# A change to a kernel

A Trainium2 kernel in Tile. Each change is traced through the code before it is run; then its result is given, and at the end why.

## The inputs

From the reference program:

~~~python
D_MODEL = 1024
BATCH = 1
SEQ = 128
DEPTH = 2
DEC_BATCH = 1
DEC_SEQ = 1024
PAST_LEN = 128
GRID_W = 64
N_EVEN = (DEPTH + 1) // 2
N_ODD = DEPTH // 2
HEAD_DIM = 64
ATTN_WIDTH = D_MODEL // 2
N_Q_HEADS = ATTN_WIDTH // HEAD_DIM
N_KV_HEADS = N_Q_HEADS // 4
Q_PER_KV = N_Q_HEADS // N_KV_HEADS
KV_WIDTH = N_KV_HEADS * HEAD_DIM
CONV_WIDTH = D_MODEL - ATTN_WIDTH
WINDOW = 128
BLOCK = 128
ROPE_BASE = 10000.0
ROPE_FREQS = HEAD_DIM // 4
ATTN_SCALE = HEAD_DIM ** -0.5
NEG = -1e30
POOL_WIDTH = D_MODEL
POOL_SIZES = (2, 4, 8, 16)
N_POOL_GROUPS = len(POOL_SIZES)
POOL_GROUP = POOL_WIDTH // N_POOL_GROUPS
EPS = 1e-6
EVEN_SIZES = (CONV_WIDTH, CONV_WIDTH, CONV_WIDTH, CONV_WIDTH, ATTN_WIDTH, KV_WIDTH, KV_WIDTH, ATTN_WIDTH)
EVEN_IN = sum(EVEN_SIZES)
EVEN_SPLITS = tuple(int(s) for s in np.cumsum(EVEN_SIZES)[:-1])
ODD_IN = 2 * POOL_WIDTH
kernel_name = "hybrid_diffusion_prefix_conv_swa_pool_step"
_first_inputs = setup_inputs
_narrow_inputs = setup_inputs
~~~

The reference program's inputs, by name, type and shape:

~~~text
x_prompt: float32 [1, 128, 1024]
x_sample: float32 [1, 1024, 1024]
cache_k: float32 [1, 1, 128, 2, 64]
cache_v: float32 [1, 1, 128, 2, 64]
c: float32 [1, 1024]
c_ctx: float32 [1024]
ada_w_e: float32 [1, 1024, 3072]
ada_b_e: float32 [1, 3072]
norm_g_e: float32 [1, 1024]
w_in_e: float32 [1, 1024, 3328]
conv_w: float32 [1, 3, 512]
conv_b: float32 [1, 512]
q_norm_g: float32 [1, 64]
k_norm_g: float32 [1, 64]
sink: float32 [1, 8]
w_out_e: float32 [1, 1024, 1024]
ada_w_o: float32 [1, 1024, 3072]
ada_b_o: float32 [1, 3072]
norm_g_o: float32 [1, 1024]
w_in_o: float32 [1, 1024, 2048]
pool_w: float32 [1, 4, 256, 256]
pool_scale: float32 [1, 1024]
w_out_o: float32 [1, 1024, 1024]
~~~

## The kernel

This version passes the check below. Parts that the changes do not touch are left out, as marked.

~~~python
from contextlib import ExitStack
import numpy as np
import concourse.bass as bass
import concourse.tile as tile
from concourse import mybir
from concourse._compat import with_exitstack
F32 = mybir.dt.float32
F32R = mybir.dt.float32r
AF = mybir.ActivationFunctionType
ALU = mybir.AluOpType
AX = mybir.AxisListType
PSUM = bass.MemoryType.PSUM
DRAM = bass.MemoryType.DRAM
P = 128
D = 1024
KT = D // P
NT = 9
CH = 384
NCH = 3
TOK = NT * P
NB = 8
EPS = 1e-6
NEG = -1e30
R_BE, R_GE, R_BO, R_GO, R_CW, R_CB, R_PS, R_END = 0, 24, 32, 56, 64, 76, 80, 88
U0, U1, UW = 8, 152, 1184
def f32(ap):
    return ap.bitcast(F32)
class Clock:
    def __init__(self):
        self.t, self.q, self.every = 0, {}, []
    def later(self, k, fn):
        self.q.setdefault(self.t + k, []).append(fn)
    def at(self, t, fn):
        self.q.setdefault(t, []).append(fn)
    def tick(self):
        self.t += 1
        for fn in self.q.pop(self.t, ()):
            fn()
        for fn in self.every:
            fn(self.t)
    def drain(self):
        while self.q:
            self.tick()
@with_exitstack
def trunk(ctx, tc, i, o):
    nc = tc.nc
    ctx.enter_context(tc.manual_schedule())
    S = ctx.enter_context(tc.tile_pool(name="S", bufs=1))
    ps = ctx.enter_context(tc.tile_pool(name="ps", bufs=1, space=PSUM))
    dram = ctx.enter_context(tc.tile_pool(name="dram", bufs=1, space=DRAM))
    V, A, T, G, Q = nc.vector, nc.scalar, nc.tensor, nc.gpsimd, nc.sync
    ck = Clock()
    later, tick = ck.later, ck.tick
    def acc(n=512):
        return ps.tile([P, n], F32, tag="acc", bufs=2, name="acc")
    def ptr(shape, dt=F32):
        return ps.tile(shape, dt, tag="tr", bufs=3, name="tr")
    def psc(n=512):
        return ps.tile([P, n], F32, tag="sc", bufs=2, name="sc")
    def po():
        return ps.tile([P, 512], F32, tag="o", bufs=1, name="po")
    def tt():
        return S.tile([P, 1024], F32, tag="t", bufs=2, name="t")
    def raw():
        return S.tile([P, 1024], F32, tag="raw", bufs=2, name="raw")
    def half_tile():
        return S.tile([P, 512], F32, tag="sg", bufs=2, name="sg")
    def wide():
        return S.tile([P, TOK], F32, tag="wide", bufs=1, name="wide")
    def split(hi, lo, src, eng=V):
        A.copy(hi, src)
        eng.tensor_tensor(out=lo, in0=src, in1=f32(hi), op=ALU.subtract)
    ident = S.tile([P, P], F32, name="ident")
    identr = S.tile([P, P], F32R, name="identr")
    ones2 = S.tile([P, 2], F32, name="ones2")
    onesr = S.tile([P, 2], F32R, name="onesr")
    mask = S.tile([P, 768], F32, name="mask")
    Lp = tc.tile_pool(name="L0", bufs=1, side="left")
    L = Lp.__enter__()
    rows = L.tile([P, P], F32, name="rows")
    crow = L.tile([16, P], F32, name="crow")
    colT = S.tile([P, R_END], F32, name="colT")
    bp1 = L.tile([P, 8], F32, name="bp1")
    gains = S.tile([P, 2, 64], F32, name="gains")
    sinkb = S.tile([P, 8], F32, name="sinkb")
    nsink = S.tile([P, 8], F32, name="nsink")
    epsc = S.tile([P, 1], F32, name="epsc")
    sc2 = S.tile([P, 2, KT], F32, name="sc2")
    c4 = L.tile([P, KT, 4], F32R, name="c4")
    ss = S.tile([P, 16], F32, name="ss")
    rstd = S.tile([P, 16], F32, name="rstd")
    sh_e = L.tile([P, KT, 2], F32, name="sh_e")
    s1_e = L.tile([P, KT, 2], F32, name="s1_e")
    sh_o = S.tile([P, KT, 2], F32, name="sh_o")
    s1_o = S.tile([P, KT, 2], F32, name="s1_o")
# ... lines 96 to 98 left out
    def load_rows(dst, r0, src):
        Q.dma_start(out=dst[r0:r0 + src.shape[0], :], in_=src)
    def vec(name):
        return i[name].rearrange("a (k p) -> (a k) p", p=P)
    load_rows(crow, 0, i["c_ctx"].rearrange("(k p) -> k p", p=P))
    load_rows(crow, 8, vec("c"))
    Q.dma_start(out=ident, in_=i["k_ident"])
    xs_dram, xp_dram = i["x_sample"][0], i["x_prompt"][0]
    def x_rows(src_p, src_s, t):
        return src_p if t == 0 else src_s[(t - 1) * P:t * P, :]
    def rsqrt(r, sq, scale, n, eng=G):
        m = S.tile([P, 10], F32, tag="nm_", bufs=2, name="nm_")[:, :n]
        eng.tensor_scalar(out=m, in0=sq, scalar1=scale, scalar2=EPS, op0=ALU.mult, op1=ALU.add)
        A.activation(r, sq, AF.Sqrt, scale=scale, bias=epsc)
        V.reciprocal(out=r, in_=r)
        eng.tensor_tensor(out=m, in0=m, in1=r, op=ALU.mult)
        eng.tensor_tensor(out=m, in0=m, in1=r, op=ALU.mult)
        eng.tensor_scalar(out=m, in0=m, scalar1=-0.5, scalar2=1.5, op0=ALU.mult, op1=ALU.add)
        eng.tensor_tensor(out=r, in0=r, in1=m, op=ALU.mult)
    def preload(fn):
        A.activation(ss[:, 15:16], epsc, fn)
    class Stream:
        def __init__(self, srcs, eng=G):
            self.eng = eng
            self.srcs, self.n_f, self.n_s, self.raws, self.w = srcs, 0, 0, {}, {}
            self.limit = len(srcs)
        def fetch(self, upto):
            while self.n_f < min(upto, self.limit):
                r = raw()
                src = self.srcs[self.n_f]
                v = r.rearrange("p (a b) -> p a b", a=src.shape[1])
                Q.dma_start(out=v, in_=src)
                self.raws[self.n_f] = v
                self.n_f += 1
        def split(self, upto, pieces=1, home=None, eng=None):
            while self.n_s < min(upto, self.limit):
                self.fetch(self.n_s + 1)
                r = self.raws.pop(self.n_s)
                pool, th, tl, bufs = home or (S, "hi", "lo", 2)
                wh = pool.tile(list(r.shape), F32R, tag=th, bufs=bufs, name="wh")
                wl = pool.tile(list(r.shape), F32R, tag=tl, bufs=bufs, name="wl")
                n = KT // pieces
                for k in range(0, KT, n):
                    split(wh[:, k:k + n], wl[:, k:k + n], r[:, k:k + n], eng or self.eng)
                self.w[self.n_s] = (wh, wl)
                self.n_s += 1
                self.fetch(self.n_s + 2)
        def start(self, k):
            self.split(k + 1)
            return self.w.pop(k)
    def wsrc(w, c0, n=P):
        return w[:, c0:c0 + n].rearrange("(k p) c -> p k c", p=P)
    def mm3(p, kt, lh, ll, rh, rl, first, last):
        T.matmul(p, lh, rh, start=first, stop=False)
        T.matmul(p, lh, rl, start=False, stop=False)
        T.matmul(p, ll, rh, start=False, stop=last)
    def zchunk(w, c, hh, hl, done):
        wh, wl = w
        p = acc(CH)
        sl = slice(c * CH, (c + 1) * CH)
        for kt in range(KT):
            mm3(p, kt, wh[:, kt, :], wl[:, kt, :], hh[:, kt, sl], hl[:, kt, sl], kt == 0, kt == KT - 1)
            if kt == KT - 1:
                later(2, lambda: done(c, p))
            if kt % 2 == 1:
                tick()
    def ztile(st, job, hh, hl, done, chunks=range(NCH)):
        w = st.start(job)
        later(3, lambda: st.split(job + 2))
        for c in chunks:
            zchunk(w, c, hh, hl, done)
    win = i["w_in_e"][0]
    C_BG, C_CG, C_XS, C_GA, C_Q, C_GB = 0, 512, 1024, 1536, 2048, 2816
    even_jobs = [("cg", 0), ("xs", 0), ("bg", 0)] + [("ga", j) for j in range(4)]
    even_jobs += [(part, j) for j in range(1, 4) for part in ("bg", "cg", "xs")] + [("gb", j) for j in range(4)]
    c0_of = {"bg": C_BG, "cg": C_CG, "xs": C_XS, "ga": C_GA, "gb": C_GB}
    st_e = Stream([wsrc(win, c0_of[part] + j * P) for part, j in even_jobs])
    X0 = S.tile([P, 4, 1024], F32, tag="y", bufs=2, name="X0")
    X1 = S.tile([P, 4, 1024], F32, tag="y", bufs=2, name="X1")
    X8 = tt()
    xt = [X0[:, k] for k in range(4)] + [X1[:, k] for k in range(4)] + [X8]
    hh = S.tile([P, KT, TOK], F32R, tag="hh", bufs=1, name="hh")
    hl = S.tile([P, KT, TOK], F32R, tag="hl", bufs=1, name="hl")
    wae = i["ada_w_e"][0]
    araw = {}
    def ada_load(kt):
        araw[kt] = L.tile([P, 2 * D], F32, tag="ar", bufs=3, name="ar")
        Q.dma_start(out=araw[kt], in_=wae[kt * P:(kt + 1) * P, 0:2 * D])
    def x_load(c):
        for t in range(3 * c, 3 * c + 3):
            Q.dma_start(out=xt[t], in_=x_rows(xp_dram, xs_dram, t))
    small = [(R_BE, vec("ada_b_e")), (R_GE, vec("norm_g_e")), (R_BO, vec("ada_b_o")), (R_GO, vec("norm_g_o")),
             (R_CW, i["conv_w"].rearrange("a w (k p) -> (a w k) p", p=P)), (R_CB, vec("conv_b")), (R_PS, vec("pool_scale"))]
    def small_load():
        if small:
            load_rows(rows, *small.pop(0))
# ... lines 195 to 207 left out
    def small_cols():
        pr = po()
        T.transpose(pr[:, :R_END], rows[:R_END, :], ident[:R_END, :R_END])
        V.tensor_copy(colT, pr[:, :R_END])
        V.tensor_scalar(out=bp1, in0=colT[:, R_BE + 8:R_BE + 16], scalar1=1.0, scalar2=None, op0=ALU.add)
    junk = tt()
    def square(t):
        A.activation(junk, xt[t], AF.Square, accum_out=ss[:, t:t + 1])
    def inv_rms(c, eng=G):
        t0 = 3 * c
        rsqrt(rstd[:, t0:t0 + 3], ss[:, t0:t0 + 3], 1.0 / D, 3, eng)
    def normed(t, act=False):
        if act:
            A.activation(xt[t], xt[t], AF.Copy, scale=rstd[:, t:t + 1])
        else:
            V.tensor_scalar(out=xt[t], in0=xt[t], scalar1=rstd[:, t:t + 1], scalar2=0.0, op0=ALU.mult, op1=ALU.add)
    ah, al = {}, {}
    def ada_split(kt):
        r = araw.pop(kt)
        for k in range(2):
            h_, l_ = (L.tile([P, D], F32R, tag=tag, bufs=3, name=tag) for tag in ("ah", "al"))
            n = D if kt < KT - 1 else 512
            for a in range(0, D, n):
                split(h_[:, a:a + n], l_[:, a:a + n], r[:, k * D + a:k * D + a + n], V)
            ah[kt, k], al[kt, k] = h_, l_
    pa = [acc(), acc(), psc(), psc()]
    def ada_mm(kt):
        for k in range(2):
            parts = [ah.pop((kt, k)), al.pop((kt, k))]
            jobs = [(c, n) for n in range(2) for c in range(2)] if kt < KT - 1 else [(c, n) for c in range(2) for n in range(2)]
            for c, n in jobs:
                T.matmul(pa[2 * k + c][:4, :], c4[:, kt, :], parts[n][:, c * 512:(c + 1) * 512],
                         start=(kt == 0 and n == 0), stop=(kt == KT - 1 and n == 1))
    def ada_cols():
        r = L.tile([4, 2 * D], F32, tag="ar", bufs=3, name="row")
# ... lines 243 to 251 left out
        m = L.tile([P, 2 * KT, 2], F32, name="m")
# ... lines 253 to 258 left out
    def x_T(c, kt):
        p = ptr([P, 3, P])
        for k in range(3):
            T.transpose(p[:, k, :], xt[3 * c + k][:, kt * P:(kt + 1) * P], ident)
        xps[c, kt] = p.rearrange("p a b -> p (a b)")
    xT0 = L.tile([P, KT, CH], F32, name="xT0")
    def keep(kt):
        p = xps.pop((0, kt))
        if kt % 2:
            V.tensor_copy(xT0[:, kt, :], p)
        else:
            A.copy(xT0[:, kt, :], p)
    hts = {}
    def modulate(c, kt):
        p = xT0[:, kt, :] if c == 0 else xps.pop((c, kt))
        ht = hts[c, kt] = L.tile([P, CH], F32, tag="ht", bufs=3, name="ht")
        for lo, hi, cond in (((0, P, 0), (P, CH, 1)) if c == 0 else ((0, CH, 1),)):
            s_, b_ = s1_e[:, kt, cond:cond + 1], sh_e[:, kt, cond:cond + 1]
            if c == 0 or kt % 2:
                V.tensor_scalar(out=ht[:, lo:hi], in0=p[:, lo:hi], scalar1=s_, scalar2=b_, op0=ALU.mult, op1=ALU.add)
            else:
                A.activation(ht[:, lo:hi], p[:, lo:hi], AF.Identity, scale=s_, bias=b_)
    def h_split(c, kt):
        cs = slice(c * CH, (c + 1) * CH)
        split(hh[:, kt, cs], hl[:, kt, cs], hts.pop((c, kt)), G if c else V)
# ... lines 284 to 313 left out
    def first_done(c):
        for n, fn in enumerate((conv_cg, conv_xs)):
            fn(0, c, a0[c][n])
    def first_tiles():
# ... lines 318 to 327 left out
        for n, (c, kt) in enumerate(order_0):
            if kt == 0:
                get = psc if c == 1 else acc
                a0[c] = [get(CH), get(CH)]
            sl = slice(c * CH, (c + 1) * CH)
            for z, (wh, wl) in zip(a0[c], w01):
                mm3(z, kt, wh[:, kt, :], wl[:, kt, :], hh[:, kt, sl], hl[:, kt, sl], kt == 0, kt == KT - 1)
            if kt == KT - 1:
                later(2, lambda c=c: first_done(c))
            if n + 3 < len(order_0) and order_0[n + 3][0] > 0:
                x_T(*order_0[n + 3])
            if n + 1 < len(order_0):
                h_split(*order_0[n + 1])
            if n + 2 < len(order_0):
                modulate(*order_0[n + 2])
            for f in extra.get(n, ()):
                f()
            tick()
    cv = {}
    def cs_(c):
        return slice(c * CH, (c + 1) * CH)
    def conv_cg(j, c, z):
        if c == 0:
            cv["p"] = wide()
        A.copy(cv["p"][:, cs_(c)], z)
# ... lines 353 to 358 left out
        def taps():
            for s0, s1 in ((0, P), (P, TOK)):
                for k, w in ((-1, w0_), (1, w2_)):
                    a, b = max(lo, s0, s0 - k), min(hi, s1, s1 - k)
                    if a < b:
                        V.scalar_tensor_tensor(out=d[:, a - lo:b - lo], in0=p[:, a + k:b + k], scalar=w, in1=d[:, a - lo:b - lo], op0=ALU.mult, op1=ALU.add)
            if j > 0:
                V.tensor_tensor(out=y[:, lo:hi], in0=y[:, lo:hi], in1=d, op=ALU.mult)
        later(1, taps)
    def conv_xs(j, c, z):
        p = cv["p"]
        V.tensor_tensor(out=p[:, cs_(c)], in0=z, in1=p[:, cs_(c)], op=ALU.mult)
        if c == NCH - 1:
            for k in range(NCH):
                later(1 + (3 if j < 3 else 1) * k, lambda k=k: conv_piece(j, k))
    def conv_bg(j, c, z):
        V.tensor_tensor(out=yc[:, j, cs_(c)], in0=z, in1=yc[:, j, cs_(c)], op=ALU.mult)
    def conv_ga(j, c, z):
        if j > 0:
            A.activation(yc[:, j, cs_(c)], z, AF.Silu)
            return
        sg = half_tile()[:, :CH]
        A.activation(sg, z, AF.Silu)
        V.tensor_tensor(out=yc[:, j, cs_(c)], in0=yc[:, j, cs_(c)], in1=sg, op=ALU.mult)
    first_tiles()
    Lp.__exit__(None, None, None)
    Q.dma_start(out=mask, in_=i["k_mask"])
    Q.dma_start(out=gains[:, 0, :], in_=i["q_norm_g"].to_broadcast([P, 64]))
    Q.dma_start(out=gains[:, 1, :], in_=i["k_norm_g"].to_broadcast([P, 64]))
    Q.dma_start(out=sinkb, in_=i["sink"].to_broadcast([P, 8]))
    V.tensor_scalar(out=nsink, in0=sinkb, scalar1=-1.0, scalar2=None, op0=ALU.mult)
    class AdaSums:
        def __init__(self, groups, get, bufs, get_s, rows, get_b, apart):
            self.get, self.bufs, self.get_s, self.rows, self.loads, self.steps, self.aw = get, bufs, get_s, rows, [], [], {}
            self.get_b, self.b = get_b, {}
            for n, (src, third, half, bias, dst) in enumerate(groups):
# ... lines 395 to 408 left out
        def fetch(self, upto):
            while self.n_l < min(upto, len(self.loads)):
                n, kt, src = self.loads[self.n_l]
                w = self.get().rearrange("p (r c) -> p r c", c=512)
                Q.dma_start(out=w, in_=src)
                for r in range(self.rows):
                    self.aw[n, kt + r] = w[:, r]
                self.n_l += 1
        def accum(self, n, kt):
            self.fetch((n * KT + kt) // self.rows + 1)
            w = self.aw.pop((n, kt))
            if kt == 0:
                self.p = [psc(), psc()]
            for cond in range(2):
                c = sc2[:, cond, kt:kt + 1]
                if kt == 0:
                    V.tensor_scalar(out=self.p[cond], in0=w, scalar1=c, scalar2=None, op0=ALU.mult)
                else:
                    V.scalar_tensor_tensor(out=self.p[cond], in0=w, scalar=c, in1=self.p[cond], op0=ALU.mult, op1=ALU.add)
            self.fetch((n * KT + kt + 1) // self.rows + self.bufs)
        def bias(self, n, src):
            self.s = {}
            if src is not None:
                self.b[n] = self.get_b()
                Q.dma_start(out=self.b[n][:1, :], in_=src)
        def prep(self, n, cond):
            self.s[n, cond] = self.get_s()
            split(self.s[n, cond][:, 0, :], self.s[n, cond][:, 1, :], self.p[cond])
        def fin(self, n, cond, half, dst):
            p = ptr([P, 512])
            s = self.s.pop((n, cond))
            for k in range(2):
                T.matmul(p[:2, :], onesr, s[:, k, :], start=(k == 0), stop=(k == 1))
            r = half_tile()
            if n not in self.b:
                A.copy(r[:1, :], p[:1, :])
            else:
                V.tensor_tensor(out=r[:1, :], in0=p[:1, :], in1=self.b[n][:1, :], op=ALU.add)
            Q.dma_start(out=dst[cond:cond + 1, half * 512:(half + 1) * 512], in_=r[:1, :])
        def hold(self):
            self.bufs = 0
        def move(self, get, bufs):
            self.get = get
            self.hold()
            while self.aw:
                self.pump()
            self.bufs = bufs
        def pump(self):
            if self.steps:
                self.steps.pop(0)()
    sums = {k: dram.tile([2, D], F32, name="sum_" + k) for k in ("gate_e", "sh", "sc", "gate_o")}
    Lp = tc.tile_pool(name="L1", bufs=1, side="left")
    L = Lp.__enter__()
    Ap = tc.tile_pool(name="A1", bufs=1, side="right")
    ada_pool = Ap.__enter__()
    Rp = tc.tile_pool(name="R1", bufs=1, side="right")
    R = Rp.__enter__()
    def aw_in(pool, tag, bufs):
        return lambda: pool.tile([P, 512], F32, tag=tag, bufs=bufs, name="aw")
    L1 = tc.tile_pool(name="L1w", bufs=1, side="left")
    ada = AdaSums([(wae, 2, h, i["ada_b_e"], sums["gate_e"]) for h in range(2)]
                  + [(i["ada_w_o"][0], th, h, None, sums[k]) for th, k in ((0, "sh"), (1, "sc")) for h in range(2)],
                  None, 5, lambda: ada_pool.tile([P, 2, 512], F32R, tag="as", bufs=2, name="as"), 1, None, True)
    wq_h = R.tile([P, KT, 512], F32R, name="wq_h")
    wq_l = R.tile([P, KT, 512], F32R, name="wq_l")
    wkv_h = L.tile([P, KT, 256], F32R, name="wkv_h")
    wkv_l = L.tile([P, KT, 256], F32R, name="wkv_l")
    Lw = L1.__enter__()
    ada.get, ada.get_b = aw_in(Lw, "aw", 5), lambda: Lw.tile([P, 512], F32, tag="b", bufs=1, name="b")
    yc = S.tile([P, 4, TOK], F32, tag="y", bufs=2, name="yc")
    qo = S.tile([P, NT, 4, P], F32, tag="y", bufs=2, name="qo")
    def load_cols(src, dst_h, dst_l, k0, nk, wait, eng=G):
        r = tt()
        v = r.rearrange("p (a b) -> p a b", a=nk)
        Q.dma_start(out=v, in_=src[k0 * P:(k0 + nk) * P, :].rearrange("(k p) c -> p k c", p=P))
        later(wait, lambda: split(dst_h[:, k0:k0 + nk, :], dst_l[:, k0:k0 + nk, :], v, eng))
    def out_gate(ft, c, z, batched):
        y = qo[:, 3 * c:3 * c + 3, ft, :]
        def fin(y, sg):
            A.activation(sg, sg if batched else z, AF.Silu)
            V.tensor_tensor(out=y, in0=y, in1=sg.rearrange("p (a b) -> p a b", b=P), op=ALU.mult)
        if not batched:
            fin(y, half_tile()[:, :CH])
            return
# ... lines 493 to 496 left out
        if c == NCH - 1:
            later(1, lambda: fin(qo[:, :, ft, :], p))
    conv_parts = {"cg": conv_cg, "xs": conv_xs, "bg": conv_bg, "ga": conv_ga}
    def even_tile(n, batched=False):
        part, j = even_jobs[n]
        if part == "gb":
            ztile(st_e, n, hh, hl, lambda c, z: out_gate(j, c, z, batched))
        else:
            ztile(st_e, n, hh, hl, lambda c, z: conv_parts[part](j, c, z))
    pace = [3, (0, 1)]
    def pump_ada(t):
        if t % pace[0] in pace[1]:
            ada.pump()
    ck.every.append(pump_ada)
    qkv_loads = [(win[:, C_Q:C_Q + 512], wq_h, wq_l, 2 * k, 2) for k in range(4)]
    qkv_loads += [(win[:, C_Q + 512:C_Q + 768], wkv_h, wkv_l, 4 * k, 4) for k in range(2)]
# ... lines 513 to 522 left out
    L1 = tc.tile_pool(name="L1k", bufs=1, side="left")
    Lk = L1.__enter__()
    kn = Lk.tile([P, NT, P], F32, name="kn")
    vn = Lk.tile([P, NT, P], F32, name="vn")
    box = {}
    def load_rope():
        box["rope"] = S.tile([P, 2, NB, 64], F32, tag="wide", bufs=1, name="rope")
        Q.dma_start(out=box["rope"], in_=i["k_rope"])
    later(4, load_rope)
    def heads(ap):
        return ap.rearrange("p (h d) -> p h d", d=64)
    def qkv_tile(t):
        pq, pk = acc(), ptr([P, 256])
        sl = slice(t * P, (t + 1) * P)
        s10 = S.tile([P, 10], F32, tag="s10", bufs=2, name="s10")
        r10 = S.tile([P, 10], F32, tag="r10", bufs=2, name="r10")
        qn = Lk.tile([P, 640], F32, tag="qn", bufs=1, name="qn")
        q3 = heads(qn)
        qdst = qo[:, t].rearrange("p a b -> p (a b)")
        def e0():
            box["sq"] = tt()
            A.activation(box["sq"][:, 0:512], pq, AF.Square)
            V.tensor_tensor(out=q3[:, 0:8], in0=heads(pq), in1=gains[:, 0:1, :].to_broadcast([P, 8, 64]), op=ALU.mult)
        def e1():
            sq = box["sq"]
            A.activation(sq[:, 512:640], pk[:, 0:128], AF.Square)
            V.tensor_tensor(out=q3[:, 8:10], in0=heads(pk[:, 0:128]), in1=gains[:, 1:2, :].to_broadcast([P, 2, 64]), op=ALU.mult)
            A.copy(vn[:, t, :], pk[:, 128:256])
            V.reduce_sum(s10, heads(sq[:, :640]), axis=AX.X)
            rsqrt(r10, s10, 1.0 / 64, 10)
# ... lines 553 to 596 left out
    kds = []
    def kd_tile(get, srcs):
        kd = get().rearrange("p (b g e d) -> p b g e d", g=2, e=2, d=64)
        for b, src in srcs:
            for g in range(2):
                for e in range(2):
                    Q.dma_start(out=kd[:, b:b + src.shape[1], g, e, :], in_=src[:, :, g * 64:(g + 1) * 64])
        kds.append(kd)
    KD_AT = {0: lambda: kd_tile(half_tile, ((0, kn[:, 0:1, :]), (1, i["cache_k"][0].rearrange("b t h d -> t b (h d)")))),
             4: lambda: kd_tile(raw, ((0, kn[:, 1:5, :]),)), 7: lambda: kd_tile(raw, ((0, kn[:, 5:8, :]),))}
    def first_beside():
        st_e.limit = 8
        st_e.split(8)
    for t in range(NT):
        if t == 7:
            assert not ada.steps, len(ada.steps)
            ck.every.remove(pump_ada)
            while ada.steps:
                ada.pump()
            later(1, first_beside)
        qkv_tile(t)
    cols_o = S.tile([P, 2, 2, KT], F32, name="cols_o")
    def odd_cols():
        for n, key in enumerate(("sh", "sc")):
            for cond in range(2):
                Q.dma_start(out=cols_o[:, n, cond, :], in_=sums[key][cond].rearrange("(k p) -> p k", p=P))
    def odd_mod():
        sv, cvw = (cols_o[:, n].rearrange("p a k -> p k a") for n in range(2))
        bc = lambda r: colT[:, r:r + 8].unsqueeze(2).to_broadcast([P, KT, 2])
        V.tensor_tensor(out=sh_o, in0=sv, in1=bc(R_BO), op=ALU.add)
        V.tensor_tensor(out=s1_o, in0=cvw, in1=bc(R_BO + 8), op=ALU.add)
        V.scalar_tensor_tensor(out=s1_o, in0=s1_o, scalar=1.0, in1=bc(R_GO), op0=ALU.add, op1=ALU.mult)
# ... lines 629 to 632 left out
    Rp = tc.tile_pool(name="R2", bufs=1, side="right")
    R = Rp.__enter__()
    kT = [R.tile([P, 2, 12 * P], F32R, name=f"kT{s}") for s in range(2)]
    vt = R.tile([P, 2, 10, 2, 64], F32R, name="vt")
    kvc = half_tile()
    vc = kvc[:, 0:128]
    Q.dma_start(out=vc, in_=i["cache_v"][0, 0].rearrange("t h d -> t (h d)"))
    C_POS, P_POS = (2, 5, 8), 11
    def col_of(b):
        return b + b // 2
    def cols(s, c0):
        return kT[s][:, :, c0 * P:(c0 + 1) * P]
    def v_split(v0, nb, src):
        dst = vt[:, :, v0:v0 + nb]
        split(dst[:, :, :, 0, :], dst[:, :, :, 1, :], src.rearrange("p b (g d) -> p g b d", g=2))
# ... lines 648 to 652 left out
        def place():
            split(cols(0, P_POS), cols(1, P_POS), p[:, 0])
            split(cols(0, C_POS[0]), cols(1, C_POS[0]), p[:, 1])
            for c in C_POS[1:]:
                A.copy(cols(0, c), f32(cols(0, C_POS[0])))
                V.tensor_copy(cols(1, c), f32(cols(1, C_POS[0])))
            v_split(9, 1, vn[:, 0:1, :])
            v_split(8, 1, vc.unsqueeze(1))
        later(1, place)
    def kv_half(half, g):
        p = ptr([P, 4, P])
        for b in range(4):
            T.transpose(p[:, b, :], kds[1 + half][:, b, g].rearrange("p a b -> p (a b)"), ident)
        def place():
            dst = [k[:, g, 6 * half * P:6 * (half + 1) * P].rearrange("p (a b) -> p a b", a=2)[:, :, 0:2 * P] for k in kT]
            split(*dst, p.rearrange("p (a c) b -> p a (c b)", a=2))
            if g == 1:
                v_split(4 * half, 4, vn[:, 1 + 4 * half:5 + 4 * half, :])
        later(1, place)
# ... lines 672 to 674 left out
    at = {}
    def segs(t):
        if t == 0:
            return P_POS, 1, [9], 256
        n = t - 1
        if n == 0:
            return 0, 3, [0, 1, 8], 384
        if n == NB - 1:
            return 8, 3, [8, n - 1, n], 0
        c0 = col_of(n - 1)
        order = [8 if c in C_POS else c - c // 3 for c in range(c0, c0 + 4)]
        return c0, 4, order, 128
    def nkeys(u):
        return segs(u[0])[1]
    def blocks(u):
        return segs(u[0])[2]
    ab = {}
    def att_bufs():
        ab["qT"] = S.tile([P, 2, 512], F32R, tag="t", bufs=2, name="qTb")
        ab["qd"] = S.tile([P, 2, 4, 2, 64], F32R, tag="t", bufs=2, name="qdb")
    def att_qd(u):
        t, g = u
        qd = ab["qd"][:, units.index(u) % 2]
        src = heads(qo[:, t, 2 * g:2 * g + 2, :].rearrange("p a b -> p (a b)"))
        split(qd[:, :, 0, :], qd[:, :, 1, :], src, G)
    def att_qT(u):
        p = ptr([P, 4, P], F32R)
        for h in range(4):
            T.transpose(p[:, h, :], ab["qd"][:, units.index(u) % 2, h].rearrange("p a b -> p (a b)"), identr)
        at[u, "pq"] = p
    def att_qc(u):
        qT = ab["qT"][:, units.index(u) % 2, :]
        A.copy(qT, f32(at.pop((u, "pq")).rearrange("p a b -> p (a b)")))
        at[u, "qT"] = qT
        for k in ("mx", "nm", "es", "dn"):
            at[u, k] = S.tile([P, 4], F32, tag=k, bufs=4, name=k)
    def att_sc(u, hs):
        t, g = u
        c0, n = segs(t)[:2]
        for h in hs:
            p = psc()
            for s in range(2):
                T.matmul(p[:, :n * P], at[u, "qT"][:, h * P:(h + 1) * P], kT[s][:, g, c0 * P:(c0 + n) * P], start=(s == 0), stop=(s == 1))
            at[u, "ps", h] = p
    def att_max(u, hs):
        t, g = u
        nk = nkeys(u) * P
        m0 = segs(t)[3]
        for h in hs:
            s = L.tile([P, 512], F32, tag="s", bufs=10, name="s")
            at[u, "s", h] = s
            V.tensor_tensor_reduce(out=s[:, :nk], in0=at.pop((u, "ps", h))[:, :nk], in1=mask[:, m0:m0 + nk],
                                   op0=ALU.add, op1=ALU.max, scale=1.0, scalar=-3e38, accum_out=at[u, "mx"][:, h:h + 1])
        hsl, gs = slice(hs[0], hs[-1] + 1), slice(4 * g + hs[0], 4 * g + hs[-1] + 1)
        V.scalar_tensor_tensor(out=at[u, "nm"][:, hsl], in0=at[u, "mx"][:, hsl], scalar=-0.125, in1=nsink[:, gs], op0=ALU.mult, op1=ALU.min)
    def att_exp(u, hs):
        nk = nkeys(u) * P
        for h in hs:
            s = at[u, "s", h][:, :nk]
            A.activation(s, s, AF.Exp, scale=0.125, bias=at[u, "nm"][:, h:h + 1], accum_out=at[u, "dn"][:, h:h + 1])
    def att_es(u):
        g = u[1]
        V.tensor_tensor(out=at[u, "es"], in0=at[u, "nm"], in1=sinkb[:, 4 * g:4 * g + 4], op=ALU.add)
    def att_ee(u):
        A.activation(at[u, "es"], at[u, "es"], AF.Exp)
    def att_den(u):
        V.tensor_tensor(out=at[u, "dn"], in0=at[u, "dn"], in1=at[u, "es"], op=ALU.add)
        V.reciprocal(out=at[u, "dn"], in_=at[u, "dn"])
    def att_p(u):
        nk = nkeys(u) * P
        for h in range(4):
            s = at[u, "s", h][:, :nk]
            G.tensor_scalar(out=s, in0=s, scalar1=at[u, "dn"][:, h:h + 1], scalar2=0.0, op0=ALU.mult, op1=ALU.add)
    def att_pT(u, kk):
        p = ptr([P, 4, P])
        for h in range(4):
            T.transpose(p[:, h, :], at[u, "s", h][:, kk * P:(kk + 1) * P], ident)
        at[u, "pp", kk] = p
    def att_pc(u, kk):
        pT = L.tile([P, 2, 512], F32R, tag="pT", bufs=3, name="pT")
        split(pT[:, 0, :], pT[:, 1, :], at.pop((u, "pp", kk)).rearrange("p a b -> p (a b)"))
        at[u, "pT", kk] = pT
    def att_av(u, kk):
        n = nkeys(u)
        if kk == 0:
            at[u, "o"] = po()
        v = vt[:, u[1], blocks(u)[kk]].rearrange("p a b -> p (a b)")
        pT = at.pop((u, "pT", kk))
        for s in range(2):
            T.matmul(at[u, "o"], v, pT[:, s, :], start=(kk == 0 and s == 0), stop=(kk == n - 1 and s == 1))
    def att_out(u):
        t, g = u
        tmp = L.tile([P, 2, P], F32, tag="om", bufs=1, name="om")
        p4 = at.pop((u, "o")).rearrange("p (f e q) -> p f e q", f=2, e=2)
        dst = qo[:, t, 2 * g:2 * g + 2, :]
        A.copy(tmp[0:64], p4[64:128, :, 0, :])
        A.copy(tmp[64:128], p4[0:64, :, 1, :])
        V.tensor_tensor(out=dst[0:64], in0=p4[0:64, :, 0, :], in1=tmp[0:64], op=ALU.add)
        V.tensor_tensor(out=dst[64:128], in0=p4[64:128, :, 1, :], in1=tmp[64:128], op=ALU.add)
    def plan_unit(u, t0):
        at_ = lambda k, f, *a: ck.at(t0 + k, lambda: f(u, *a))
        at_(0, att_qd)
        at_(3, att_qT)
# ... lines 778 to 794 left out
    def swap_L():
        nonlocal Lp, L
        L1.__exit__(None, None, None)
        Lp.__exit__(None, None, None)
        Lp = tc.tile_pool(name="L2", bufs=1, side="left")
        L = Lp.__enter__()
        att_bufs()
    t0 = ck.t + 10
    ck.at(t0, swap_L)
    def no_limit():
        st_e.limit = len(even_jobs)
        st_e.fetch(9)
# ... lines 807 to 814 left out
    def swap_pools(name):
        nonlocal Lp, Rp, L, R
        Lp.__exit__(None, None, None)
        Rp.__exit__(None, None, None)
        Lp = tc.tile_pool(name="L" + name, bufs=1, side="left")
        L = Lp.__enter__()
        Rp = tc.tile_pool(name="R" + name, bufs=1, side="right")
        R = Rp.__enter__()
    wo = {}
    def plan_wo(src, t0, gap, wait, name):
        def open_():
            swap_pools(name)
            for half, pool in enumerate((L, R)):
                wo[half] = (pool.tile([P, KT, 512], F32R, name=f"woh{half}"), pool.tile([P, KT, 512], F32R, name=f"wol{half}"))
        ck.at(t0, open_)
        for n in range(8):
            half, k = divmod(n, 4)
            ck.at(t0 + gap * n, lambda half=half, k=k: load_cols(src[:, half * 512:(half + 1) * 512], *wo[half], 2 * k, 2, wait, V))
    def ysplit(parts):
        yh = S.tile([P, KT, P], F32R, tag="hi", bufs=2, name="yh")
        yl = S.tile([P, KT, P], F32R, tag="lo", bufs=2, name="yl")
        for k, src in enumerate(parts):
            split(yh[:, 4 * k:4 * k + 4, :], yl[:, 4 * k:4 * k + 4, :], src)
        return yh, yl
    def load_gate(cond, key, dst):
        Q.dma_start(out=dst, in_=sums[key][cond:cond + 1, :].to_broadcast([P, D]))
    def out_phase(src_x, parts, gates, after, tail, n_t=NT, get_x=raw):
        def load_x(t):
            x = get_x()
            Q.dma_start(out=x, in_=src_x(t))
            return x
        nxt = [load_x(0), ysplit(parts(0))]
        for t in range(n_t):
            x, (yh, yl) = nxt
            gate = gates[0 if t == 0 else 1]
            def prefetch(t=t):
                nxt[:] = [load_x(t + 1), ysplit(parts(t + 1))]
            later(4, prefetch if t + 1 < n_t else tail)
            for c0, n in ((0, 512), (512, 512)):
                p = acc(n)
                hs = slice(c0, c0 + n)
                def evac(p=p, hs=hs, x=x, gate=gate, t=t):
                    tm = half_tile()[:, :hs.stop - hs.start]
                    V.tensor_tensor(out=tm, in0=p, in1=gate[:, hs], op=ALU.mult)
                    V.tensor_tensor(out=x[:, hs], in0=x[:, hs], in1=tm, op=ALU.add)
                    after(t, hs, x)
                half, ws = c0 // 512, slice(c0 % 512, c0 % 512 + n)
                for kt in range(KT):
# ... lines 863 to 865 left out
                    if kt % 2 == 1:
                        tick()
    plan_wo(i["w_out_e"][0], max(ck.q) + 1, 4, 5, "3")
    for n in range(17, 20):
        even_tile(n)
    gate_p, gate_s = tt(), S.tile([P, D], F32, tag="wide", bufs=1, name="gate_s")
    load_gate(0, "gate_e", gate_p)
    load_gate(1, "gate_e", gate_s)
    y1d = dram.tile([TOK, D], F32, name="y1d")
    hh2 = S.tile([P, KT, TOK], F32R, tag="hh", bufs=1, name="hh2")
    hl2 = S.tile([P, KT, TOK], F32R, tag="hl", bufs=1, name="hl2")
    def even_after(t, hs, x):
# ... lines 878 to 881 left out
        st = {}
        def norm():
            Q.dma_start(out=y1d[sl, :], in_=x)
            xn = tt()
            A.activation(xn, x, AF.Square, accum_out=ss[:, t:t + 1])
            rsqrt(rstd[:, t:t + 1], ss[:, t:t + 1], 1.0 / D, 1, V)
            V.tensor_scalar(out=xn, in0=x, scalar1=rstd[:, t:t + 1], scalar2=None, op0=ALU.mult)
            st["xn"] = xn
        def trans(q):
            p = ptr([P, 4, P])
            for k in range(4):
                T.transpose(p[:, k, :], st["xn"][:, (4 * q + k) * P:(4 * q + k + 1) * P], ident)
            st[q] = p
        def mod(q):
            if q == 0:
                st["h"] = tt()
            for k in range(4):
                kt = 4 * q + k
                A.activation(st["h"][:, kt * P:(kt + 1) * P], st[q][:, k, :], AF.Identity,
                             scale=s1_o[:, kt, cond:cond + 1], bias=sh_o[:, kt, cond:cond + 1])
        def fin():
            hv = st["h"].rearrange("p (k t) -> p k t", t=P)
            V.tensor_copy(hh2[:, :, sl], hv)
            V.tensor_tensor(out=hl2[:, :, sl], in0=hv, in1=f32(hh2[:, :, sl]), op=ALU.subtract)
# ... lines 906 to 916 left out
    def st_o_first():
        st_o.fetch(1)
        later(3, lambda: st_o.split(1, 2))
    out_phase(lambda t: x_rows(xp_dram, xs_dram, t), lambda t: (yc[:, :, t * P:(t + 1) * P], qo[:, t]), (gate_p, gate_s), even_after, st_o_first)
    swap_pools("4")
    ptab = L.tile([P, 4, 2, 2, 8], F32, name="ptab")
    Q.dma_start(out=ptab, in_=i["k_ptab"])
    ada = AdaSums([(i["ada_w_o"][0], 2, h, i["ada_b_o"], sums["gate_o"]) for h in range(2)], tt, 1,
                  lambda: S.tile([P, 2, 512], F32R, tag="wide", bufs=1, name="as"), 2, half_tile, False)
    zT = [S.tile([P, 4, TOK], F32, tag="y", bufs=2, name=f"zT{k}") for k in range(2)]
    ub = [L.tile([P, UW], F32, name=f"u{k}") for k in range(3)]
# ... lines 928 to 931 left out
    def pool_w_load(gi):
        r = tt()[:, :512].rearrange("p (a b) -> p a b", a=2)
        Q.dma_start(out=r, in_=i["pool_w"][0, gi].rearrange("(k p) c -> p k c", p=P))
        def fin():
            wh = L.tile([P, 2, 256], F32R, tag="pmh", bufs=2, name="pmh")
            wl = L.tile([P, 2, 256], F32R, tag="pml", bufs=2, name="pml")
            split(wh, wl, r)
            pws[gi] = (wh, wl)
        later(6, fin)
    def pool_chain(k):
# ... lines 942 to 946 left out
        def add(step):
            n = UW - (2 << step) + 1
            if step == 0:
                pw["s"] = L.tile([P, UW], F32, tag="pw", bufs=2, name="pw")
                V.tensor_tensor(out=pw["s"][:, 0:n], in0=u[:, 0:n], in1=u[:, 1:n + 1], op=ALU.add)
            else:
                s, d = pw["s"], 1 << step
                V.tensor_tensor(out=s[:, 0:n], in0=s[:, 0:n], in1=s[:, d:n + d], op=ALU.add)
        def mean():
            s = pw["s"]
            for si, (x0, n) in enumerate(((U0 - hw, P), (U1 - hw, D))):
                for e, c0 in ((0, x0), (1, x0 + n - hw)):
                    V.tensor_tensor(out=s[:, c0:c0 + hw], in0=s[:, c0:c0 + hw], in1=ptab[:, gi, si, e, :hw], op=ALU.mult)
            V.scalar_tensor_tensor(out=s[:, a:b], in0=s[:, a:b], scalar=1.0 / w, in1=u[:, U0:U1 + D], op0=ALU.mult, op1=ALU.subtract)
        def fin():
            s = pw["s"]
            dh = R.tile([P, TOK], F32R, tag="dh", bufs=3, name="dh")
            dl = R.tile([P, TOK], F32R, tag="dl", bufs=3, name="dl")
            for dst, src, n in ((0, U0 - hw, P), (P, U1 - hw, D)):
                split(dh[:, dst:dst + n], dl[:, dst:dst + n], s[:, src:src + n])
            dts[k] = (dh, dl)
# ... lines 968 to 972 left out
    def u_done(k, c, z):
        u = ub[k % 3]
        if c == 0:
            A.copy(u[:, U0:U0 + P], z[:, :P])
            A.copy(u[:, U1:U1 + 256], z[:, P:])
        else:
            b = U1 + 256 + (c - 1) * CH
            A.copy(u[:, b:b + CH], z)
        done_u[k] = done_u.get(k, 0) + 1
        if done_u[k] == NCH:
            pool_chain(k)
    def pool_mix(gi):
        wh, wl = pws.pop(gi)
        dd = [dts.pop(2 * gi + e) for e in range(2)]
        for ct in range(2):
            ft = 2 * gi + ct
            cs = slice(ct * P, (ct + 1) * P)
            for c in range(NCH):
                sl = slice(c * CH, (c + 1) * CH)
                p = acc(CH)
                for k2 in range(2):
                    dh, dl = dd[k2]
                    mm3(p, k2, wh[:, k2, cs], wl[:, k2, cs], dh[:, sl], dl[:, sl], k2 == 0, k2 == 1)
                later(2, lambda p=p, ft=ft, sl=sl: A.activation(zT[ft // 4][:, ft % 4, sl], p, AF.Copy, scale=colT[:, R_PS + ft:R_PS + ft + 1]))
                tick()
    def g_done(k, c, z):
        sg = half_tile()[:, :CH]
        A.activation(sg, z, AF.Silu)
        y = zT[k // 4][:, k % 4, c * CH:(c + 1) * CH]
        V.tensor_tensor(out=y, in0=y, in1=sg, op=ALU.mult)
    def pump_odd(t):
        if t % 2 == 0:
            ada.pump()
    td = dram.tile([4, 4, P, 512], F32, name="td")
    wow = i["w_out_o"][0]
    def plan_blocks(t0):
        def open_():
            swap_pools("5")
            for half, pool in enumerate((L, R)):
                wo[half] = (pool.tile([P, KT, 512], F32R, name=f"woh{half}"), pool.tile([P, KT, 512], F32R, name=f"wol{half}"))
        ck.at(t0, open_)
        def unit(j):
            r, sums_ = [], {}
            def load():
                for kt in (j, j + 4):
                    r.append(tt())
                    Q.dma_start(out=r[-1], in_=wow[kt * P:(kt + 1) * P, :])
            def weights(e, half):
                split(wo[half][0][:, j + 4 * e, :], wo[half][1][:, j + 4 * e, :], r[e][:, half * 512:(half + 1) * 512])
            def piece(ti):
                b11, b12, b21, b22 = (r[e][:, h * 512:(h + 1) * 512] for e in range(2) for h in range(2))
                if ti in (0, 2):
                    d = sums_[ti] = L.tile([P, 512], F32, tag="st", bufs=2, name="st")
                else:
                    d = {1: b11, 3: b21}[ti]
                a_, b_ = {0: (b12, b11), 1: (b22, sums_.get(0)), 2: (b22, b12), 3: (b21, b11)}[ti]
                V.tensor_tensor(out=d, in0=a_, in1=b_, op=ALU.subtract)
                Q.dma_start(out=td[ti, j], in_=d)
            load()
            for n, (e, half) in enumerate(((0, 0), (0, 1), (1, 0), (1, 1))):
                later(4 + n, lambda e=e, half=half: weights(e, half))
            for n, ti in enumerate((2, 0, 1, 3)):
                later(8 + 2 * n, lambda ti=ti: piece(ti))
        for j in range(4):
            ck.at(t0 + 1 + 18 * j, lambda j=j: unit(j))
    def odd_out():
        gate_p, gate_s = tt(), S.tile([P, D], F32, tag="wide", bufs=1, name="gate_s")
        load_gate(0, "gate_o", gate_p)
        load_gate(1, "gate_o", gate_s)
        dst = lambda t: x_rows(o["y_prompt"][0], o["y_sample"][0], t)
        blocks = {"11": [w[:, 0:4] for w in wo[0]], "21": [w[:, 4:8] for w in wo[0]], "22": [w[:, 4:8] for w in wo[1]]}
        xs = {}
        def open_blocks():
            ta, tb = (S.tile([P, 8192], F32R, tag=tag, bufs=1, name="tb") for tag in ("hh", "hl"))
            stage = []
            def load(ti, k):
                stage.append(raw())
                Q.dma_start(out=stage[-1].rearrange("p (k c) -> p k c", k=2), in_=td[ti, 2 * k:2 * k + 2].rearrange("k p c -> p k c"))
            def done(t_, k):
                split(t_[:, 0, 2 * k:2 * k + 2], t_[:, 1, 2 * k:2 * k + 2], stage.pop(0).rearrange("p (k c) -> p k c", k=2))
            pieces, at_tick = [], (3, 5, 7, 11, 13, 15, 17, 19)
            for ti in (1, 2, 0, 3):
                t_ = (ta, tb)[ti // 2][:, 4096 * (ti % 2):4096 * (ti % 2 + 1)].rearrange("p (h k c) -> p h k c", h=2, k=4)
                blocks["t%d" % (ti + 1)] = [t_[:, h] for h in range(2)]
                pieces += [(ti, k, t_) for k in range(2)]
            for n, (ti, k, t_) in enumerate(pieces):
                if n < 2:
                    load(ti, k)
                else:
                    later(at_tick[n - 2] + 1, lambda ti=ti, k=k: load(ti, k))
                later(at_tick[n], lambda t_=t_, k=k: done(t_, k))
            for e in range(2):
                later(at_tick[6 + e] + 1, lambda e=e: load_xs(0, e))
        def load_xs(pr, e):
            xs[pr, e] = raw()
            t = 1 + 2 * pr + e
            Q.dma_start(out=xs[pr, e], in_=y1d[t * P:(t + 1) * P, :])
        def y_(t, kh):
            return zT[kh][:, :, t * P:(t + 1) * P]
        n_a = [0]
        def slot():
            n_a[0] += 1
            return S.tile([P, 2, 4, P], F32R, tag=("hi", "lo")[n_a[0] % 2], bufs=2, name="ab")
        flat = lambda ap: ap.rearrange("p a b -> p (a b)")
        sf = {}
        def prep(pr, name):
            t1, t2 = 1 + 2 * pr, 2 + 2 * pr
            s = slot()
            part = mask[:, 0:512].rearrange("p (a b) -> p a b", b=P)
            sub = lambda out, a, b: V.tensor_tensor(out=out, in0=a, in1=b, op=ALU.subtract)
            if name == "p1":
                sf[pr] = [L.tile([P, 4, P], F32, tag="st", bufs=2, name="sf") for k in range(2)]
                G.tensor_tensor(out=sf[pr][0], in0=y_(t2, 0), in1=y_(t2, 1), op=ALU.add)
                G.tensor_tensor(out=sf[pr][1], in0=sf[pr][0], in1=y_(t1, 0), op=ALU.subtract)
                src = y_(t1, 0)
            elif name == "p2":
                src = y_(t1, 1)
            elif name == "p3":
                src = part
                sub(src, y_(t1, 1), sf[pr][1])
            elif name == "p4":
                src = y_(t2, 1)
            elif name == "p5":
                src = sf[pr][0]
            elif name == "p6":
                src = sf[pr][1]
            elif name == "p7":
                src = part
                sub(src, y_(t1, 0), y_(t2, 0))
            split(s[:, 0], s[:, 1], src)
            ready[pr, name] = s
        right = {"p1": "11", "p2": "21", "p3": "22", "p4": "t4", "p5": "t1", "p6": "t2", "p7": "t3"}
        orders = [["p1", "p2", "p3", "p6", "p7", "p5", "p4"]] + [["p1", "p2", "p6", "p7", "p5", "p3", "p4"]] * 3
        seq = [(pr, name) for pr in range(4) for name in orders[pr]]
        ready, tmp, seen = {}, {}, set()
        def out(pr, e, half, c, tm, store=True):
            hs = slice(half * 512, (half + 1) * 512)
            V.tensor_tensor(out=tm, in0=c, in1=gate_s[:, hs], op=ALU.mult)
            def add():
                if (pr, e) not in xs:
                    return later(1, add)
                x = xs[pr, e]
                V.tensor_tensor(out=x[:, hs], in0=x[:, hs], in1=tm, op=ALU.add)
                if store:
                    Q.dma_start(out=dst(1 + 2 * pr + e)[:, hs], in_=x[:, hs])
            add()
        def after(pr, name, p):
            add = lambda out, a, b: V.tensor_tensor(out=out, in0=a, in1=b, op=ALU.add)
            u2, u3 = (tmp[pr, "u"][:, k * 512:(k + 1) * 512] for k in range(2)) if (pr, "u") in tmp else (None, None)
            seen.add((pr, name))
            if name == "p1":
                tmp[pr, "p1"] = half_tile()
                A.copy(tmp[pr, "p1"], p)
            elif name == "p2":
                add(p, p, tmp[pr, "p1"])
                out(pr, 0, 0, p, half_tile())
            elif name == "p6":
                u = tmp[pr, "u"] = tt()
                add(u[:, 0:512], p, tmp[pr, "p1"])
            elif name == "p7":
                add(u3, p, u2)
                if pr == 3:
                    c = half_tile()
                    out(pr, 1, 0, u3, c, store=False)
            elif name == "p5":
                add(u2, p, u2)
                add(p, p, u3)
                out(pr, 1, 1, p, half_tile())
            elif name == "p4":
                if pr == 3:
                    out(pr, 1, 0, p, u3)
                else:
                    add(p, p, u3)
                    out(pr, 1, 0, p, u3)
                    later(1, lambda: load_xs(pr + 1, 1))
            if name == "p3":
                tmp[pr, "p3"] = p
            if name in ("p3", "p5") and {(pr, "p3"), (pr, "p5")} <= seen:
                p = tmp[pr, "p3"]
                add(p, p, u2)
                out(pr, 0, 1, p, u2)
                if pr < 3:
                    later(1, lambda: load_xs(pr + 1, 0))
        def first_pair():
            for n in range(2):
                prep(*seq[n])
        later(1, open_blocks)
        def nothing():
            pass
        out_phase(lambda t: y1d[t * P:(t + 1) * P, :], lambda t: (zT[0][:, :, t * P:(t + 1) * P], zT[1][:, :, t * P:(t + 1) * P]), (gate_p, gate_s),
                  lambda t, hs, x: Q.dma_start(out=dst(t)[:, hs], in_=x[:, hs]), first_pair, 1, tt)
        for n, (pr, name) in enumerate(seq):
            if n + 2 < len(seq):
                later(1, lambda n=n: prep(*seq[n + 2]))
            p = (acc, psc, lambda: ptr([P, 512]))[n % 3]()
            a = ready.pop((pr, name))
            bh, bl = blocks[right[name]]
            for kt in range(4):
                mm3(p, kt, a[:, 0, kt], a[:, 1, kt], bh[:, kt], bl[:, kt], kt == 0, kt == 3)
                if kt == 3:
                    later(1, lambda pr=pr, name=name, p=p: after(pr, name, p))
                if kt % 2 == 1:
                    tick()
    def u_chunk(n, w, c):
        zchunk(w, c, hh2, hl2, lambda c_, z: u_done(order[n], c_, z))
    later(1, lambda: pool_w_load(3))
    w_a = st_o.start(0)
    def more(n, upto):
        st_o.limit = n
        st_o.fetch(upto)
    more(2, 2)
    later(4, lambda: st_o.split(2))
    later(8, lambda: more(2 * KT, 3))
    u_chunk(0, w_a, 0)
    u_chunk(0, w_a, 1)
    w_b = st_o.start(1)
    u_chunk(1, w_b, 0)
    u_chunk(1, w_b, 1)
    u_chunk(0, w_a, 2)
    later(3, lambda: st_o.split(3))
    u_chunk(1, w_b, 2)
    preload(AF.Silu)
    for n in range(2, KT):
        w = st_o.start(n)
        later(3, lambda n=n: st_o.split(n + 2))
        if n % 2 == 0:
            pool_w_load(order[n] // 2)
        if n == 4:
            later(8, lambda: ck.every.append(pump_odd))
        for c in range(NCH):
            if n % 2 == 0 and n > 2 and c == 0:
                pool_mix(order[n] // 2 + 2)
            u_chunk(n, w, c)
    for n in range(KT):
        if n == 0:
            pool_mix(1)
        if n == 1:
            ck.every.remove(pump_odd)
            while ada.steps:
                ada.pump()
            pool_mix(0)
            plan_blocks(ck.t + 8)
        ztile(st_o, KT + n, hh2, hl2, lambda c, z, n=n: g_done(order[n], c, z))
    odd_out()
    ck.drain()
    Lp.__exit__(None, None, None)
    Rp.__exit__(None, None, None)
_INS = ["x_prompt", "x_sample", "cache_k", "cache_v", "c", "c_ctx", "ada_w_e", "ada_b_e", "norm_g_e", "w_in_e",
        "conv_w", "conv_b", "q_norm_g", "k_norm_g", "sink", "w_out_e", "ada_w_o", "ada_b_o", "norm_g_o", "w_in_o",
        "pool_w", "pool_scale", "w_out_o"]
_OUTS = [("y_prompt", (1, 128, 1024)), ("y_sample", (1, 1024, 1024)), ("new_cache_k", (1, 1, 128, 2, 64)), ("new_cache_v", (1, 1, 128, 2, 64))]
def _tables():
    f = np.float32
    q = np.arange(P)[:, None]
    j = np.arange(P)[None, :]
    mask = np.zeros((P, 768), f)
    mask[:, 128:256] = np.where(j >= q, 0, NEG)
    mask[:, 512:640] = np.where(j <= q, 0, NEG)
    inv = (f(10000.0) ** (-np.arange(16, dtype=f) / f(16))).astype(f)
    tok = np.arange(1024)
    row, col = (tok // 64).astype(f), (tok % 64).astype(f)
    ang = np.stack([row[:, None] * inv, col[:, None] * inv], axis=1).astype(f)
    cos, sin = np.cos(ang).astype(f), np.sin(ang).astype(f)
    rope = np.empty((2, 1024, 2, 2, 16), f)
    rope[0, :, :, 0], rope[0, :, :, 1] = cos, cos
    rope[1, :, :, 0], rope[1, :, :, 1] = -sin, sin
    rope = rope.reshape(2, 8, P, 64).transpose(2, 0, 1, 3)
    ptab = np.ones((P, 4, 2, 2, 8), f)
# ... lines 1241 to 1247 left out
def kernel(**inputs):
# ... lines 1249 to 1256 left out
    for name, a in arrays.items():
        ins[name[3:]] = nc.dram_tensor(name, a.shape, mybir.dt.from_np(a.dtype), kind="ExternalInput").ap()
    for name, shape in _OUTS:
        outs[name] = nc.dram_tensor("out_" + name, shape, F32, kind="ExternalOutput").ap()
# ... lines 1261 to 1265 left out
~~~

## The check

Each version is built for the chip and then run in the instruction-level simulator with its race detector on. The run must end, and the outputs must be finite and agree with the reference within bounds. A version can fail by a data race, a semaphore race, a deadlock, NaN or inf, wrong values, a read of memory that it has not written, or a refusal by the build. The simulator fills memory that was never written with NaN and refuses most reads of bytes that still belong to an earlier tile. Tile gives a tile its slot at its first write; tiles of one tag take their slots in the order in which the code first writes them, while other ready work may be reordered; a deadlock over slots is found when the kernel is built.

## Change 1, to the kernel above

~~~diff
--- before.py
+++ after.py
@@ -1064,9 +1064,9 @@
             for e in range(2):
                 later(at_tick[6 + e] + 1, lambda e=e: load_xs(0, e))
         def load_xs(pr, e):
-            xs[pr, e] = raw()
+            xs[pr, e] = (raw(), ck.t)
             t = 1 + 2 * pr + e
-            Q.dma_start(out=xs[pr, e], in_=y1d[t * P:(t + 1) * P, :])
+            Q.dma_start(out=xs[pr, e][0], in_=y1d[t * P:(t + 1) * P, :])
         def y_(t, kh):
             return zT[kh][:, :, t * P:(t + 1) * P]
         n_a = [0]
@@ -1109,9 +1109,9 @@
             hs = slice(half * 512, (half + 1) * 512)
             V.tensor_tensor(out=tm, in0=c, in1=gate_s[:, hs], op=ALU.mult)
             def add():
-                if (pr, e) not in xs:
+                if (pr, e) not in xs or ck.t < xs[pr, e][1] + 4:
                     return later(1, add)
-                x = xs[pr, e]
+                x = xs[pr, e][0]
                 V.tensor_tensor(out=x[:, hs], in0=x[:, hs], in1=tm, op=ALU.add)
                 if store:
                     Q.dma_start(out=dst(1 + 2 * pr + e)[:, hs], in_=x[:, hs])
~~~

### Trace

1. The diff, hunk by hunk.
- Hunk 1, `load_xs`: `xs[pr, e]` becomes a tuple of a `raw()` tile (tag "raw", bufs=2, [128, 1024] fp32) and the trace-time tick; the DMA from `y1d` targets element 0. No shape or index changes.
- Hunk 2, `add` in `out`: the add into `x[:, hs]` and its store are deferred until 4 ticks after the load. It touches `tm`: `half_tile()` (tag "sg", bufs=2), `u2`, `u3` (halves of a "t" tile, bufs=2).

2. Tuple use. `xs` in `odd_out` is read only in `load_xs` and `add`; both now index `[0]`. No instruction, engine or operand is added; only trace order moves.

3. Tick base. Let s be `ck.t` at entry to `odd_out`. `open_blocks` runs at s+1. `load_xs(0, e)` runs at s+1+`at_tick[6+e]`+1, so s+19 and s+21. `out_phase` with `n_t=1` runs 2 halves × 4 ticks and ends at s+8. Its lines 863 to 865 are left out; only the printed ticks are counted. Item n of `seq` ticks twice, and `later(1, ...after...)` is set before the second tick, so `after` for item n runs at s+10+2n. Times below are relative to s.

4. Pair 0, order p1, p2, p3, p6, p7, p5, p4, at 10, 12, 14, 16, 18, 20, 22.
- 10: `A.copy(tmp[pr, "p1"], p)` writes sg tile A.
- 12: `out(0, 0, 0, p, half_tile())` writes sg tile B. Its add moves from 19 to 23.
- 16: `add(u[:, 0:512], p, tmp[pr, "p1"])` is the last read of A.
- 20: p5 writes sg tile C, in A's freed slot. Its add, on `xs[0, 1]`, moves from 21 to 25. `out(0, 0, 1, p, u2)` adds at 23, and `load_xs(1, 0)` is set for 21.
- 22: `out(0, 1, 0, p, u3)` adds at 25, and `load_xs(1, 1)` is set for 23.

5. Do the "raw" slots hold? At 21 both hold `xs[0, 0]` and `xs[0, 1]`. `load_xs(1, 0)` on Q needs one of them released, and a release follows the stores of that tile. Before, both stores of `xs[0, 0]` were traced on Q at 19 and 20, ahead of the load at 21. Now they are traced at 23, and those of `xs[0, 1]` at 25, all behind the load on the same Q stream. If `tc.manual_schedule()` keeps trace order on Q, the load waits for a slot that only later Q instructions free: a cycle. The body of `manual_schedule` is not printed. If ready work is reordered, the stores can pass the load, so the sg tag is tested next.

6. Do the "sg" slots hold? At 24, p1 of pair 1 writes tile D on ScalarE. B is released by the add at 23, so D gets a slot. At 25 C is released by its add. At 26, p2 of pair 1 writes tile E in C's slot; its add needs `xs[1, 0]`, stamped 21, ready from 25. Under reordering the sg tag closes for this trip.

7. The "t" slots. `out_phase` took `x` from `tt`, and `gate_p` too; both are finished by about tick 12. `u` of pair 0 is written at 16 and read last at 25. `u` of pair 1 is written at p6, n=9, tick 28. There is no shortage here.

8. Middle trip, pair 1: p1 24, p2 26, p6 28, p7 30, p5 32, p3 34, p4 36. The stamps are 21 and 23, so every add runs at once. `load_xs(2, 0)` runs at 35 and `load_xs(2, 1)` at 37, after the stores at 34 and 36. Pair 2's p2 at 40 needs 39, and p5 at 46 needs 41; neither is deferred. Last trip: stamps 49 and 51; p2 at 54, and p7 at 58 with `store=False`; nothing deferred. For pair 3, p4 overwrites `u3` at 64, after p5 read it at 60.

9. Values under deferral. `u2` and `u3` of pair 0 are not rewritten between their mult (20, 22) and their add (23, 25). The closures keep pair 0's keys, so the values are unchanged, and Tile's dependency tracking orders each add after its load.

10. Weighing. Only pair 0 changes. The decisive point is step 5: the printed code traces `load_xs(1, 0)` at 21 on Q with both "raw" slots held, and the releasing stores come later on that same queue. The kernel enters `tc.manual_schedule()` and places each instruction by tick, which points to trace order being the issue order. The forecast is a slot deadlock found at build. A pass remains possible if the stores are allowed past the waiting load.

Verdict before the run: it deadlocks (chance of passing: 27 in 100).

### Result

The version deadlocked.

~~~text
DeadlockException: Deadlock detected!
Tile sf_8333 (needed by I-8335, InstTensorTensor from kernel.py::1085) is waiting for a slot of tag 'st' of pool 'L5' (bufs=2); all of that tag's slots are held by sf_8175, sf_8176.
Tile raw_8204 (needed by I-8205, InstDMACopy from kernel.py::1069) is waiting for a slot of tag 'raw' (without tag= or offset=, a tile's tag is its name) of pool 'S' (bufs=2); all of that tag's slots are held by raw_8172, raw_8202.
If the tiles on a line above must be live at the same time, raise bufs= for their tag or give some of them another tag.
  line 1261, in kernel: with tile.TileContext(nc) as tc:
~~~

## Trying a fix

Step 5 found it: raw_8204 is `xs[1, 0]`; raw_8172 and raw_8202 are `xs[0, 0]` and `xs[0, 1]`. Pair 2's sf_8333, waiting for pair 1's sf_8175 and sf_8176, is downstream. Each reload must follow its tile's second store, so `add` should schedule it, keeping the four-tick delay.

~~~diff
--- before.py
+++ after.py
@@ -1116,4 +1116,7 @@
                 if store:
                     Q.dma_start(out=dst(1 + 2 * pr + e)[:, hs], in_=x[:, hs])
+                    if pr < 3 and (pr, e, "stored") in seen:
+                        later(1, lambda: load_xs(pr + 1, e))
+                    seen.add((pr, e, "stored"))
             add()
         def after(pr, name, p):
@@ -1145,5 +1148,4 @@
                     add(p, p, u3)
                     out(pr, 1, 0, p, u3)
-                    later(1, lambda: load_xs(pr + 1, 1))
             if name == "p3":
                 tmp[pr, "p3"] = p
@@ -1152,6 +1154,4 @@
                 add(p, p, u2)
                 out(pr, 0, 1, p, u2)
-                if pr < 3:
-                    later(1, lambda: load_xs(pr + 1, 0))
         def first_pair():
             for n in range(2):
~~~

Pair 0 stores at 23 and 25, so the reloads come at 24 and 26, behind the stores that release their slots. Pair 1's p2 add then waits from 26 to 28. Its "sg" tile and p1's are both free before p5 asks at 32, and later pairs keep their ticks. The remaining risk is a longer-lived "sg" or "t" tile meeting a left-out line, which looks small. Chance of passing: 90 in 100.

The patched version passed the check.

The run confirms that the build finds slots for every tile and that the outputs agree; the patched version was not run on a chip. The patch cures the order and keeps the four-tick delay. It gives up some lead: pair 1's reloads move from 21 and 23 to 24 and 26, and its p2 add from 26 to 28. The three hunks were run together, so none is proven alone.

## Why change 1 failed

The rule comes from the message and the code: a tile needs a free slot at its first write, and under `tc.manual_schedule()` the stores that free one stand behind the waiting load on `Q`. Before the change both stores of `xs[0, 0]` were traced at s+19 and s+20, ahead of the load at s+21.

The 'st' wait likely follows: pair 1's `sf` tiles, written at s+19, have VectorE reads at s+27 and s+29. Those stand behind the add on `xs[1, 0]` at s+26, which waits for the stuck load, so pair 2's `sf` at s+33 finds no slot.

On a chip. The build stops while the instructions are being ordered, so no program exists and nothing reaches a chip.

The trace in hindsight. Step 5 decided it: load at 21, releasing stores at 23 and 25, same queue. The result settles its doubt and that of step 10: the stores do not pass the waiting load. The patched version bears this out, since the same delay passes once each reload is traced after its releasing stores.

Step 7 is not shown false, but one claim in it is uncounted: "both are finished by about tick 12". The printed ticks of `out_phase` end at 8, and the last `evac` timing lies in left-out lines, so 12 was a guess, not a count.

Step 3 rested on left-out lines 863 to 865; step 5 rested on the unprinted `manual_schedule`. No step examined tag 'st', which the message also names.

To carry over. When a change defers the last reader of a tile in a manually scheduled Tile kernel, check that the next load into the same tag is still traced after the releasing store on their shared queue, counting live tiles against `bufs`.
